# A change to a kernel

A Trainium2 kernel in raw Bass for eight cores. Each change is traced through the code before it is run; then its result is given, and at the end why.

## The inputs

From the reference program:

~~~python
D_MODEL = 1024
BATCH = 8
SEQ = 2048
DEPTH = 2
DEC_BATCH = 128
DEC_SEQ = 1
PAST_LEN = 16384
D_MIX = D_MODEL
D_A = 3 * D_MIX // 8
D_C = 3 * D_MIX // 8
D_B = D_MIX - D_A - D_C
POOL_WINDOWS = (2, 4, 8, 16)
N_POOL_GROUPS = len(POOL_WINDOWS)
POOL_GROUP_DIM = D_B // N_POOL_GROUPS
POOL_STATE = max(POOL_WINDOWS) - 1
CONV_A_WIDTH = 31
CONV_C_WIDTH = 3
D_IN = 2 * D_A + D_B + 3 * D_C
D_FF = 4 * D_MODEL
D_PLE = 256
EPS = 1e-6
def setup_inputs(seed: int = 0) -> dict:
    key = jax.random.key(seed)
    ks = jax.random.split(key, 32)
    f32 = jnp.float32
    nrm = lambda k, shape, s: jax.random.normal(k, shape, f32) * s
    return {
        "x_prompt": nrm(ks[0], (BATCH, SEQ, D_MODEL), 1.0),
        "x_sample": nrm(ks[1], (DEC_BATCH, DEC_SEQ, D_MODEL), 1.0),
        "state_conv_a": nrm(ks[2], (DEPTH, DEC_BATCH, CONV_A_WIDTH - 1, D_A), 1.0),
        "state_pool": nrm(ks[3], (DEPTH, DEC_BATCH, POOL_STATE, D_B), 1.0),
        "state_conv_c": nrm(ks[4], (DEPTH, DEC_BATCH, CONV_C_WIDTH - 1, D_C), 1.0),
        "p_prompt": nrm(ks[5], (DEPTH, BATCH, SEQ, D_PLE), 1.0),
        "p_sample": nrm(ks[6], (DEPTH, DEC_BATCH, DEC_SEQ, D_PLE), 1.0),
        "norm_mix_g": 1.0 + nrm(ks[7], (DEPTH, D_MODEL), 0.05),
        "w_in": nrm(ks[8], (DEPTH, D_MODEL, D_IN), D_MODEL ** -0.5),
        "conv_a_w": nrm(ks[9], (DEPTH, CONV_A_WIDTH, D_A), CONV_A_WIDTH ** -0.5),
        "conv_a_b": nrm(ks[10], (DEPTH, D_A), 0.02),
        "ln_a_g": 1.0 + nrm(ks[11], (DEPTH, D_A), 0.05),
        "ln_a_b": nrm(ks[12], (DEPTH, D_A), 0.02),
        "pool_w": nrm(ks[13], (DEPTH, N_POOL_GROUPS, POOL_GROUP_DIM, POOL_GROUP_DIM), POOL_GROUP_DIM ** -0.5),
        "pool_scale": 1.0 + nrm(ks[14], (DEPTH, D_B), 0.1),
        "conv_c_w": nrm(ks[15], (DEPTH, CONV_C_WIDTH, D_C), CONV_C_WIDTH ** -0.5),
        "w_out": nrm(ks[16], (DEPTH, D_MIX, D_MODEL), D_MIX ** -0.5),
        "norm_mlp_g": 1.0 + nrm(ks[17], (DEPTH, D_MODEL), 0.05),
        "w_up": nrm(ks[18], (DEPTH, D_MODEL, D_FF), D_MODEL ** -0.5),
        "w_down": nrm(ks[19], (DEPTH, D_FF, D_MODEL), D_FF ** -0.5),
        "norm_ple_g": 1.0 + nrm(ks[20], (DEPTH, D_MODEL), 0.05),
        "w_ple_gate": nrm(ks[21], (DEPTH, D_MODEL, D_MODEL), D_MODEL ** -0.5),
        "w_ple_proj": nrm(ks[22], (DEPTH, D_PLE, D_MODEL), D_PLE ** -0.5),
        "final_norm_g": 1.0 + nrm(ks[23], (D_MODEL,), 0.05),
    }
~~~

## The kernel

This version passes the check below. Parts that the changes do not touch are left out, as marked.

~~~python
import numpy as np
from contextlib import ExitStack
import concourse.bass as bass
import concourse.mybir as mybir
from concourse.bass_utils import run_bass_kernel_spmd
F32 = mybir.dt.float32
BF16 = mybir.dt.bfloat16
ALU = mybir.AluOpType
AF = mybir.ActivationFunctionType
AX = mybir.AxisListType
NCORES = 8
D = 1024
# ... lines 13 to 15 left out
SEGW = 1040
# ... lines 17 to 20 left out
DEPTH = 2
EPS = 1e-6
WIN = (2, 4, 8, 16)
NSLOT = 8
NSQ = 3
NQ, NDM = 24, 5
# ... lines 27 to 29 left out
P_CAB, P_LNG, P_LNB, P_PSC, P_CCW, P_QB, P_QG, P_QH, NPARAM = 56, 62, 68, 74, 78, 96, 144, 192, 240
class Tile:
    def __init__(self, idx, seg, li, s0, ph, ns=0):
        self.idx, self.li, self.s0, self.ph, self.ns = idx, li, s0, ph, ns
        self.lo, self.wp = s0 * 128, ph * 128
        self.w, self.h0 = self.wp + ns, seg * 1024 + s0 * 128
SEG_TILES = [
    [Tile(0, 0, 0, 0, 4), Tile(1, 0, 1, 4, 4)],
    [Tile(2, 1, 0, 0, 3), Tile(3, 1, 1, 3, 3), Tile(4, 1, 2, 6, 2, NS_TOK)],
]
PASSES = [(l, seg) for l in range(DEPTH) for seg in range(2)]
LAST = len(PASSES) - 1
def phase_order(ph, n, tiles, s_tail=0, r_head=0):
# ... lines 43 to 50 left out
def pass_steps(n):
    l, seg = PASSES[n]
    tiles = SEG_TILES[seg]
    main = phase_order("out", 8, tiles, r_head=OUT_HEAD)
    main += phase_order("up", 32, tiles, r_head=UP_HEAD)
    for ph, m, t in phase_order("down", 8, tiles, s_tail=1):
# ... lines 57 to 62 left out
    after = [[] for _ in range(len(main) + 1)]
    def later(i, lag):
        cols = lag * 512
# ... lines 66 to 71 left out
    seen = {}
    for i, (ph, m, t) in enumerate(main):
        if ph in norm_of and (ph != "ple" or n == LAST):
# ... lines 75 to 90 left out
    nx = [(c, t) for t in norm_tiles(n) for c in range(8)]
# ... lines 92 to 97 left out
    after[ends] += [("norm", "nx", 0, t) for t in norm_tiles(n)]
# ... lines 99 to 106 left out
        out += extra
# ... lines 108 to 121 stand in the diff
    rows = [("np", "ple", c, t) for t in past for c in range(8)]
# ... lines 123 to 137 left out
    def inc(self, name, *key, by=1):
        self.now[name] = self.now.get(name, 0) + by
        self.made[(name,) + key] = self.now[name]
        return self.sem(name), by
    def dma(self, name, *key):
        return self.inc(name, *key, by=16)
# ... lines 144 to 148 left out
    def wait_ge(self, name, *key):
        v = self.marks.value((name,) + key)
        if self.past.get(name, 0) < v:
            self.eng.wait_ge(self.marks.sem(name), v)
            self.past[name] = v
def h_label(kind, n, c, t):
# ... lines 155 to 157 left out
        return "h", "down", n, c, t.idx
# ... lines 159 to 165 stand in the diff
        self.nc = bass.Bass("TRN2", target_bir_lowering=False)
        self.es = ExitStack()
        self.counted = counted
    def dram_in(self, name, shape):
        return self.nc.dram_tensor(name, list(shape), F32, kind="ExternalInput").ap()
    def dram_out(self, name, shape):
        return self.nc.dram_tensor(name, list(shape), F32, kind="ExternalOutput").ap()
    def sb(self, name, shape, dt):
        return self.es.enter_context(self.nc.sbuf_tensor(name, list(shape), dt))
    def declare(self):
        di, do = self.dram_in, self.dram_out
        self.xt = di("xt", [128, 8, TP])
        self.pt = di("pt", [DEPTH, 128, 2, TP])
        self.prm = di("prm", [128, NPARAM])
# ... lines 180 to 186 stand in the diff
            "w_in": di("w_in", [DEPTH, 17, 128, 1024]), "w_out": di("w_out", [DEPTH, 8, 128, 1024]),
# ... lines 188 to 200 left out
    def alloc(self):
        nc, sb = self.nc, self.sb
        self.M = Marks(nc, self.es, self.counted)
        self.H = sb("H", [128, 8, TP], F32)
        self.N = sb("N", [128, 8, SEGW], BF16)
        self.R = sb("R", [128, 32 * SEGW], BF16)
        self.HID = self.R[:, :].rearrange("p (c t) -> p c t", c=32)
        at = {"R": 0}
        def carve(home, shape, dt, lo=None):
            n = 1
            for s in shape:
                n *= s
            if lo is None:
                lo = at[home]
                at[home] = (lo + n * (4 if dt == F32 else 2) + 31) // 32 * 32
                assert at[home] <= 32 * SEGW * 2, (home, at[home])
            hi = lo + n * (4 if dt == F32 else 2)
            v = self.R[:, lo // 2:hi // 2]
            if dt == F32:
                v = v.bitcast(F32)
            if len(shape) == 2:
                v = v.rearrange("p (a b) -> p a b", a=shape[0])
# ... lines 223 to 235 stand in the diff
        self.V = carve("R", [10, 128], F32)
# ... lines 237 to 239 left out
        self.STU = carve("R", [2, 32], F32)
        self.STV = carve("R", [3, 18], F32)
        self.SCC = carve("R", [3, NS_TOK, 2], F32)
        self.FQ = [self.N[:, 4 + i // 2, (i % 2) * 512:(i % 2) * 512 + 512] for i in range(8)]
        self.PPL = self.N[:, 0:4, 0:512].rearrange("p i (k c) -> p i k c", k=4)
        self.WS = [sb("WS%d" % i, [128, 8, 128], BF16) for i in range(NSLOT)]
        self.DG = sb("DG", [128, NQ, NDM, 128], BF16)
# ... lines 247 to 250 left out
        self.WT = self.PT[:, :, :].rearrange("p c t -> p (c t)")[:, 0:NQ * NDM * 8 * 2].bitcast(F32)
# ... lines 252 to 256 left out
        self.PRM = sb("PRM", [128, NPARAM], F32)
        self.LNH = sb("LNH", [128, 12], F32)
        self.CST = sb("CST", [128, 8], F32)
        self.MSK = sb("MSK", [128, 16], F32)
        self.ONF = sb("ONF", [128, 128], F32)
        self.ONB = sb("ONB", [128, 128], BF16)
        self.BKF = sb("BKF", [128, 128], F32)
        self.BKB = sb("BKB", [128, 128], BF16)
        self.PW = sb("PW", [128, DEPTH, 2, 128], BF16)
        self.INVW = sb("INVW", [128, 2], F32)
        self.INVC = sb("INVC", [128, 2, 8, 2], F32)
        self.FIX = sb("FIX", [128, 8, 2], F32)
        self.RS = sb("RS", [128, SEGW], F32)
        self.ACC = self.RS[:, 0:512].rearrange("p (q m) -> p q m", q=4)
        self.SQ = [sb("SQ%d" % i, [128, 512], BF16) for i in range(NSQ)]
        stat = self.SQ[0][:, :].bitcast(F32)
        self.M2, self.RSTD = stat[:, 0:128], stat[:, 128:256]
        small = self.SQ[1][:, :].bitcast(F32)
        self.YAS = small[:, 0:48].rearrange("p (a b) -> p a b", a=3)
        self.TAS = small[:, 48:96].rearrange("p (a b) -> p a b", a=3)
# ... lines 277 to 283 stand in the diff
        self.bank_of = {}
# ... lines 285 to 291 stand in the diff
                i = len(of) % size
# ... lines 293 to 299 stand in the diff
                    sig(("glu", n, m, t.idx), ("glu", n, m, t.idx))
# ... lines 301 to 307 stand in the diff
                elif what == "gate":
# ... lines 309 to 319 left out
    def mix_order(self, n):
        seg = PASSES[n][1]
        tiles = SEG_TILES[seg]
# ... lines 323 to 325 left out
        if n == 0:
# ... lines 327 to 336 stand in the diff
        return self.UTW[n == 0][0:2]
# ... lines 338 to 354 left out
    def pe_program(self):
        nc, M = self.nc, self.M
        pe = Side(M, nc.tensor)
        holder, rest, slots, open_ = [None] * 8, list(range(8)), {}, {}
        def bank(key, freed_by, keep=False):
# ... lines 360 to 377 left out
        def project(key, freed_by, i, rhs, cols, order=range(8), k0=0):
# ... lines 379 to 385 left out
        def side_by_side(groups, rhs, cols, ks, part):
            for key, freed_by, i in groups if part != "last" else []:
                open_[key] = bank(key, freed_by)
            for at, k in enumerate(ks):
                moving = rhs(k)
                for key, freed_by, i in groups:
                    end = part != "first" and at == len(ks) - 1
                    ins = nc.tensor.matmul(open_[key][:, 0:cols], self.slot(i)[:, k, :], moving,
                                           start=(part != "last" and at == 0), stop=end)
                    if end:
                        ins.then_inc(*M.inc("mm", *key))
                        self.wdone[i] = key
        def sums(kind, n, c, t):
            at = self.sum_count.get((kind, n, t.idx), 0)
            self.sum_count[(kind, n, t.idx)] = at + 1
            if at == 0:
                if kind == "mlp":
                    freed_by = "lnv", kind, n, t.idx
                elif kind == "fin" or n == LAST and kind == "nx":
                    freed_by = "fo", kind, n, 7, t.idx
                else:
                    freed_by = "n", kind, n, 7, t.idx
                bank(("ss", kind, n, t.idx), freed_by, keep=True)
            pb = self.PB[self.bank_of[("ss", kind, n, t.idx)]]
            added = kind in POOLED and n >= 0
            if added:
                pe.wait_ge("pooled", kind, n, c, t.idx)
# ... lines 413 to 419 stand in the diff
        def give_back(kind, n, t):
            rest.append(self.bank_of[("ss", kind, n, t.idx)])
# ... lines 422 to 427 stand in the diff
            elif what in ("nm", "np") and m == 7:
                give_back(kind, n - 1, t)
            elif what == "a":
# ... lines 431 to 436 stand in the diff
            elif what == "u":
                us = [(("u", n, i, t.idx), ("us", n, i, t.idx), weight("w_in", n, 6 + i)) for i in range(2 if n == 0 else 0)]
# ... lines 439 to 454 stand in the diff
                for dm in range(NDM):
# ... lines 456 to 458 left out
        def ln_sums(n, g):
            if g == 0:
# ... lines 461 to 475 stand in the diff
                ins = nc.tensor.matmul(self.PB[self.bank_of[("ln_q", n)]][:, 0:128], self.BKB[:], self.YSQ[:, q, :],
# ... lines 477 to 490 left out
        def pool_map(n, tiles):
            for i in range(2):
                for t in tiles:
                    pb = bank(("pool", n, i, t.idx), ("mix_b", n, i, t.idx))
# ... lines 495 to 501 stand in the diff
                for t in SEG_TILES[PASSES[n][1]]:
                    gate(n, m, t, False)
        def mixing(n, seg):
            tiles = SEG_TILES[seg]
# ... lines 506 to 537 left out
        def out_rows(n, t):
            def rows(k):
                if k < 3:
                    pe.wait_ge("mix_a%d" % k, n)
                    if t.ns:
                        pe.wait_ge("mix_as", n, k)
                elif k < 5:
# ... lines 545 to 551 stand in the diff
            def groups(tile):
# ... lines 553 to 558 left out
                        side_by_side(groups(tile), out_rows(n, tile), tile.w, MIX_ORDER[:5], "first")
                side_by_side(groups(t), out_rows(n, t), t.w, MIX_ORDER[5:], "last")
            elif m == 0:
                side_by_side(groups(t), out_rows(n, t), t.w, MIX_ORDER, "all")
        def up(n, m, t):
            def rows(k):
                pe.wait_ge("np", n, k, t.idx)
                return self.N[:, k, t.lo:t.lo + t.w]
# ... lines 567 to 586 left out
            def rows(k):
                pe.wait_ge("n", "ple", n, k, t.idx)
                return self.NP[:, k, t.lo:t.lo + t.w]
# ... lines 590 to 633 left out
        for n, (l, seg) in enumerate(PASSES):
# ... lines 635 to 642 left out
    def act_program(self):
        nc, M = self.nc, self.M
        act = Side(M, nc.scalar)
        def psum(*key):
            act.wait_ge("mm", *key)
            return self.PB[self.bank_of[key]]
        def ring(bufs, of, key):
            i, held = of[key]
            if held is not None:
# ... lines 652 to 658 stand in the diff
            r = self.root(kind, n, t)
            act.wait_ge("sum", kind, n, self.sum_end[(kind, n, t.idx)], t.idx)
            pb = self.PB[self.bank_of[("ss", kind, n, t.idx)]]
            nc.scalar.activation(r, pb[:, 0:t.w], AF.Ln, bias=self.CST[:, 0:1]).then_inc(*M.inc("lnv", kind, n, t.idx))
            act.wait_ge("lnv", kind, n, t.idx)
            nc.scalar.activation(r, r, AF.Exp, scale=-1.0 if kind == "mlp" else -0.5).then_inc(*M.inc("rs", kind, n, t.idx))
        warmed = [0]
        def warm(func):
            if warmed[0]:
                act.wait_ge("warm", warmed[0])
            warmed[0] += 1
            nc.scalar.activation(self.CST[:, 4:5], self.CST[:, 1:2], func).then_inc(*M.inc("warm", warmed[0]))
        def u_copy(n, i, t):
            pb = psum("u", n, i, t.idx)
            ins = nc.scalar.copy(self.u_rows(n)[i][:, t.s0:t.s0 + t.ph, 2:130], pb[:, 0:t.wp].rearrange("p (s m) -> p s m", s=t.ph))
# ... lines 674 to 688 stand in the diff
            for q in range(j * 8, j * 8 + 8):
                ins = nc.scalar.activation(self.YQ[:, q, :], self.YQ[:, q, :], AF.Identity, bias=self.col(P_QH + l * 24 + q),
                                           scale=self.col(P_QG + l * 24 + q))
# ... lines 692 to 695 left out
            nc.scalar.activation(self.T[:], self.YQ[:, j * 8:j * 8 + 8, :], AF.Tanh).then_inc(*M.inc("th", n, j))
# ... lines 697 to 708 left out
        def mixing(n, l, seg):
            for what, j, t in self.mix_order(n):
# ... lines 711 to 714 left out
                elif what == "c":
                    cc = ring(self.SIG, self.sig_of, ("cc", n, j, t.idx))
                    nc.scalar.copy(cc[:, 0:t.w], psum("cc", n, j, t.idx)[:, 0:t.w]).then_inc(*M.inc("cc", n, j, t.idx))
                elif what == "gate":
# ... lines 719 to 724 stand in the diff
                    silu_samples(n, l)
# ... lines 726 to 732 stand in the diff
                square(kind, n, m, t)
            elif what == "norm":
                inverse(kind, n, t)
            elif what == "out":
                act.wait_ge("h", "out", n, m, t.idx)
                nc.scalar.activation(self.N[:, m, t.lo:t.lo + t.w], self.H[:, m, t.h0:t.h0 + t.w], AF.Copy,
                                     scale=self.gain("mlp", n, m)).then_inc(*M.inc("np", n, m, t.idx))
            elif what == "up":
# ... lines 741 to 743 left out
                pb = self.PB[self.bank_of[("up", n, m, t.idx)]]
# ... lines 745 to 761 stand in the diff
                    s = ring(self.SIG, self.sig_of, ("glu", n, m, t.idx))
                    nc.scalar.activation(s[:, 0:t.w], pb[:, 0:t.w], AF.Tanh, scale=0.5).then_inc(*M.inc("sg", n, m, t.idx))
                elif what == "u":
# ... lines 765 to 770 stand in the diff
    def dve_program(self):
        nc, M = self.nc, self.M
        dve = Side(M, nc.vector)
        def psum(*key):
            dve.wait_ge("mm", *key)
            return self.PB[self.bank_of[key]]
# ... lines 777 to 785 left out
        def normed(kind, n, c, t):
            buf = self.N if kind == "nx" else self.NP
            if kind == "nx":
                dve.wait_ge(*h_label(kind, n, c, t))
# ... lines 790 to 805 stand in the diff
            dve.wait_ge("sg", n, j, t.idx)
            av = psum("av", n, j, t.idx)
            if PASSES[n][1] == 1:
                nc.vector.scalar_tensor_tensor(
                    self.STA[:, j, t.s0 * 4:(t.s0 + t.ph) * 4].rearrange("p (s m) -> p s m", s=t.ph),
                    s[:, 0:t.wp].rearrange("p (s m) -> p s m", s=t.ph)[:, :, 124:128], 1.0,
                    av[:, 0:t.wp].rearrange("p (s m) -> p s m", s=t.ph)[:, :, 124:128], op0=ALU.add, op1=ALU.mult)
# ... lines 813 to 820 stand in the diff
            chained(nc.vector.scalar_tensor_tensor(self.YAS[:, j, :], self.STA[:, j, 32:48], self.CAWT[:, j, 30:31],
# ... lines 822 to 862 left out
        def samples_centred(n):
            dve.wait_ge("m2_s", n)
            mean = psum("ln_ss", n)[:, 0:16]
            nc.vector.scalar_tensor_tensor(self.LNS[:, 1, :], psum("ln_qs", n)[:, 0:16], float(D) / DA, self.LNS[:, 0, :],
                                           op0=ALU.mult, op1=ALU.subtract).then_inc(*M.inc("var_s", n))
# ... lines 868 to 873 left out
                                    ).then_inc(*M.inc("xn_s", n))
# ... lines 875 to 894 stand in the diff
                chained(ins)
                chained(nc.vector.tensor_tensor(self.FIX[:], sums[:, :, 2:4], self.INVC[:, i, :, :], op=ALU.mult))
                ins = nc.vector.tensor_tensor(out[:, :, 0:2], self.FIX[:], u[:, :, 2:4], op=ALU.subtract)
            ins.then_inc(*M.inc("pld", n, i))
# ... lines 899 to 906 left out
        def conv_c(n, l, seg, j):
# ... lines 908 to 920 left out
            if seg == 1:
# ... lines 922 to 925 left out
                ins = nc.vector.scalar_tensor_tensor(a, v0, w0, a, op0=ALU.mult, op1=ALU.add)
# ... lines 927 to 933 stand in the diff
            g = self.SIG[self.sig_of[("ple", n, m, t.idx)][0]][:, 0:t.w]
# ... lines 935 to 939 left out
            nc.vector.scalar_tensor_tensor(h, g, 0.5, h, op0=ALU.mult, op1=ALU.add).then_inc(*M.inc("h", "ple", n, m, t.idx))
# ... lines 941 to 944 left out
        def mixing(n, l, seg):
# ... lines 946 to 954 stand in the diff
                if n > 0 and g < len(SEG_TILES[1 - seg]):
# ... lines 956 to 963 stand in the diff
# ... lines 964 to 974 left out
# ... lines 975 to 980 stand in the diff
            for t in tiles[1:]:
# ... lines 982 to 1035 left out
        nc.vector.tensor_scalar(self.PRM[:, P_QG:NPARAM], self.PRM[:, P_QG:NPARAM], 0.5, None, op0=ALU.mult).then_inc(*M.inc("halves"))
        past(0, 0)
        for n, (l, seg) in enumerate(PASSES):
            if n > 0:
                past(n, seg)
            for what, kind, m, t in A_STEPS[n]:
# ... lines 1042 to 1054 left out
                if n == 0 and what == "nm" and m == 7 and t is SEG_TILES[0][0]:
                    dve.wait_ge("blk_in")
                    chained(nc.vector.tensor_scalar(self.MSK[:], self.MSK[:], 0.5, None, op0=ALU.mult))
                    nc.vector.tensor_scalar(self.BKB[:], self.BKF[:], 1.0 / D, None, op0=ALU.mult)
# ... lines 1059 to 1066 stand in the diff
    def pool_program(self):
        nc, M = self.nc, self.M
        pool = Side(M, nc.gpsimd)
        count = [0]
        def load(i):
            name, n, at = self.worder[i]
            if i >= NSLOT:
                pool.wait_ge("mm", *self.wdone[i - NSLOT])
            k = 4 if name == "w_pp" else 8
            nc.gpsimd.dma_start(out=self.WS[i % NSLOT][:, 0:k, :],
                                in_=self.wd[name][PASSES[n][0], at].rearrange("p (k n) -> p k n", k=k)
                                ).then_inc(*M.dma("w%d" % (i % NSLOT), i))
# ... lines 1079 to 1115 left out
            nc.gpsimd.tensor_copy(t4[0:64, :, 2:130], t2[0:64, :, 2:130]).then_inc(*M.inc("tw", n, i))
        def add_conv(n):
            pool.wait_ge("yq", n, 1)
            chained(nc.gpsimd.tensor_tensor(self.ACC, self.YQ[:, 0:4, :], self.YQ[:, 4:8, :], op=ALU.add))
            for g in (2, 3):
                pool.wait_ge("yq", n, g)
                chained(nc.gpsimd.tensor_tensor(self.ACC, self.ACC, self.YQ[:, g * 4:g * 4 + 4, :], op=ALU.add))
            pool.wait_ge("yq", n, 4)
            nc.gpsimd.tensor_tensor(self.ACC, self.ACC, self.YQ[:, 16:20, :], op=ALU.add).then_inc(*M.inc("ln_acc", n))
# ... lines 1125 to 1139 left out
        for n in range(LAST + 1):
            behind = 0
            for what, kind, m, t in STEPS[n]:
                if what in ("out", "up"):
# ... lines 1144 to 1156 stand in the diff
        begin = [self.worder.index(("w_in", n, 6)) for n in range(LAST + 1)]
        for i in range(NSLOT, len(self.worder)):
            name, n, at = self.worder[i]
            if name == "w_down" and at == 24:
                load_p(n)
            if name == "w_down" and at == 8 and n == LAST:
                pool.wait_ge("mm", "up", n, 31, SEG_TILES[PASSES[n][1]][-1].idx)
                for k in range(4):
                    nc.gpsimd.dma_start(out=self.PPL[:, k, :, :], in_=self.wd["w_pp"][PASSES[n][0], k].rearrange("p (k n) -> p k n", k=4)
# ... lines 1166 to 1171 stand in the diff
                if i == self.worder.index(("w_in", conv, 11)) + NSLOT:
# ... lines 1173 to 1176 left out
    def sp_program(self):
# ... lines 1178 to 1193 stand in the diff
            sp.wait_ge("ym", n, j)
# ... lines 1195 to 1201 stand in the diff
            nc.sync.dma_start(out=self.npp[l], in_=self.STU[:, :, 0:16]).then_inc(*M.dma("so_out", n, 2))
            nc.sync.dma_start(out=self.npn[l], in_=self.STU[:, :, 16:32]).then_inc(*M.dma("so_out", n, 3))
            sp.wait_ge("stv", n, 2)
# ... lines 1205 to 1215 stand in the diff
            if seg == 1:
                sp.wait_ge("mm", "down", n - 1, 7, SEG_TILES[0][-1].idx)
                nc.sync.dma_start(out=self.SCC[:], in_=self.scct[l]).then_inc(*M.dma("st_in", n))
# ... lines 1219 to 1226 stand in the diff
                nc.sync.dma_start(out=self.nap[l], in_=self.STA[:, :, 0:32]).then_inc(*M.dma("so_out", n, 0))
                nc.sync.dma_start(out=self.nan[l], in_=self.STA[:, :, 32:48]).then_inc(*M.dma("so_out", n, 1))
            for j in range(3):
                shuffle_back(n, j)
            if n == 0:
                sp.wait_ge("mm", "cb", 0, 2, SEG_TILES[0][-1].idx)
# ... lines 1233 to 1302 left out
    prm = np.concatenate([chunks(norm_mix_g, 8), chunks(norm_mlp_g, 8), chunks(norm_ple_g, 8), chunks(f(final_norm_g)[None], 8),
                          chunks(conv_a_b, 3), chunks(ln_a_g, 3), chunks(ln_a_b, 3), chunks(pool_scale, 2),
                          chunks(f(conv_c_w).reshape(DEPTH * 3, DC), 3), blocks(conv_a_b), blocks(ln_a_g), blocks(ln_a_b)], axis=1)
# ... lines 1306 to 1342 left out
    def rows(a):
        a = np.asarray(a).transpose(0, 3, 2, 1)
        return a.reshape(DEPTH, a.shape[1], -1)
# ... lines 1346 to 1358 left out
~~~

## The check

Each version is built for the chip and then run in the instruction-level simulator with its race detector on. The run must end, and the outputs must be finite and agree with the reference within bounds. A version can fail by a data race, a semaphore race, a deadlock, NaN or inf, wrong values, a read of memory that it has not written, or a refusal by the build. The simulator fills memory that was never written with NaN and refuses most reads of bytes that still belong to an earlier tile.

## Change 1, to the kernel above

~~~diff
--- before.py
+++ after.py
@@ -108,14 +108,16 @@
     return out, after[-1]
 def first_steps():
     t_a, t_b = SEG_TILES[0]
-    def squares(t):
-        return [("sq", "nx", c, t) for c in range(8)]
+    def sq(t, *cs):
+        return [("sq", "nx", c, t) for c in cs]
+    def sums(t, *cs):
+        return [("sum", "nx", c, t) for c in cs]
     def rest(t):
-        return [("sum", "nx", c, t) for c in range(8)] + [("norm", "nx", 0, t)] + [("nm", "nx", c, t) for c in range(8)]
-    out = [s for c in range(8) for s in (("sq", "nx", c, t_a), ("sum", "nx", c, t_a))] + rest(t_a)[8:]
-    out += [("u", "", i, t_a) for i in range(2)] + [("a", "", 0, t_a)] + squares(t_b)[:NSQ] + [("a", "", j, t_a) for j in (1, 2)]
-    out += [s for c in range(8) for s in ([("sq", "nx", c, t_b)] if c >= NSQ else []) + [("sum", "nx", c, t_b)]] + rest(t_b)[8:]
-    return out + [("u", "", i, t_b) for i in range(2)] + [("a", "", j, t_b) for j in range(3)]
+        return [("norm", "nx", 0, t)] + [("nm", "nx", c, t) for c in range(8)]
+    out = [s for c in range(8) for s in sq(t_a, c) + sums(t_a, c)] + rest(t_a)
+    out += [("u", "", i, t_a) for i in range(2)] + [("a", "", 0, t_a)] + sq(t_b, 0, 1) + [("a", "", 1, t_a)] + sq(t_b, 2, 3, 4)
+    out += [("a", "", 2, t_a)] + sq(t_b, 5, 6, 7) + sums(t_b, *range(8)) + rest(t_b)
+    return out + [("a", "", j, t_b) for j in range(3)] + [("u", "", i, t_b) for i in range(2)]
 def later_steps(n):
     tiles, past = SEG_TILES[PASSES[n][1]], SEG_TILES[PASSES[n - 1][1]]
     out = [("u", "", 0, t) for t in tiles] + TAIL[n - 1] + [("u", "", 1, t) for t in tiles]
@@ -159,7 +161,7 @@
     if kind == "fin":
         return "h", "ple", n, c, t.idx
     if n + 1 <= 1:
-        return ("x_in%d" % c, t.idx) if t.idx == 0 else ("x_in_t%d" % t.idx,)
+        return ("x_in%d_t%d" % (c, t.idx),) if t.idx < 2 else ("x_in_t%d" % t.idx,)
     return "h", "ple", n - 1, c, t.idx
 class Builder:
     def __init__(self, counted):
@@ -180,7 +182,7 @@
         self.caw = di("caw", [128, DEPTH, 3, 31])
         self.wt = di("wt", [DEPTH, 128, NQ * NDM * 8])
         self.blk = di("blk", [128, 128]); self.msk = di("msk", [128, 16])
-        self.gd = self.nc.dram_tensor("gd", [LAST + 1, 3, 128 * 1024], BF16).ap()
+        self.gd = self.nc.dram_tensor("gd", [LAST + 1, 3, 128 * 8 * 132], BF16).ap()
         self.yd = self.nc.dram_tensor("yd", [LAST + 1, 3, 128 * 1024], BF16).ap()
         self.pw = di("pw", [128, DEPTH, 2, 128])
         self.wd = {
@@ -223,13 +225,14 @@
             if len(shape) == 3:
                 v = v.rearrange("p (a b c) -> p a b c", a=shape[0], b=shape[1])
             return v
-        self.MIX = carve("R", [8, SEGW], BF16)
+        self.GLU = carve("R", [3, 8, 132], BF16)
+        early = at["R"] = self.mix_at(8) * 2
         self.NP = carve("R", [8, SEGW], BF16)
         sums = at["R"]
-        early = 8 * SEGW * 2
         self.UTW = {first: [carve("R", [8, 130], F32, lo=(early if first else sums) + i * 4160) for i in range(4)]
                     for first in (True, False)}
         self.YQ = carve("R", [NQ, 128], F32)
+        self.XQ = [carve("R", [512], BF16, lo=sums + i * 1024) for i in range(12)]
         self.YM = carve("R", [NQ, 128], BF16, lo=at["R"])
         self.YSQ = carve("R", [NQ, 128], BF16)
         self.GQ = carve("R", [NQ, 4 + 128], BF16, lo=at["R"])
@@ -277,7 +280,7 @@
         self.LNS = small[:, 128:160].rearrange("p (a b) -> p a b", a=2)
         self.SMT = small[:, 160:192].rearrange("p (a b) -> p a b", a=2)
         self.YSS = self.SQ[1][:, 384:432].rearrange("p (a b) -> p a b", a=3)
-        self.GC = sb("GC", [128, NQ, 4], BF16)
+        self.GC = sb("GC", [128, 3, 8, 4], BF16)
         self.VC = sb("VC", [128, 3, 2], F32)
         self.UC = sb("UC", [128, 2, 8, 2], F32)
         self.PB = [self.es.enter_context(nc.psum_tensor("pb%d" % i, [128, 512], F32)) for i in range(8)]
@@ -285,7 +288,7 @@
         self.worder, self.wdone = [], {}
         self.rings()
     def rings(self):
-        self.sig_of, self.sq_of, self.fin_of = {}, {}, {}
+        self.sig_of, self.sq_of, self.fin_of, self.first_of = {}, {}, {}, {}
         def ring(of, size):
             held = [None] * size
             def put(key, freed_by):
@@ -293,7 +296,7 @@
                 of[key] = (i, held[i])
                 held[i] = freed_by
             return put
-        sig, sq, fin = ring(self.sig_of, 2), ring(self.sq_of, NSQ), ring(self.fin_of, 8)
+        sig, sq, fin, first = ring(self.sig_of, 2), ring(self.sq_of, NSQ), ring(self.fin_of, 8), ring(self.first_of, 12)
         for n, (l, seg) in enumerate(PASSES):
             for what, kind, m, t in A_STEPS[n]:
                 if what == "a":
@@ -301,7 +304,7 @@
                 elif what == "gate":
                     sig(("ple", n - 1, m, t.idx), ("h", "ple", n - 1, m, t.idx))
                 elif what == "sq":
-                    sq((kind, n - 1, m, t.idx), ("sum", kind, n - 1, m, t.idx))
+                    first((kind, n - 1, m, t.idx), ("sum", kind, n - 1, m, t.idx))
             for what, j, t in self.mix_order(n):
                 if what == "c":
                     sig(("cc", n, j, t.idx), ("v", n, j, t.idx))
@@ -327,10 +330,15 @@
             out[4:4] = [("c", 0, t) for t in tiles]
             out += [("ln", 0, None), ("silu", 0, None)]
         else:
-            out += [("c", 0, tiles[0]), ("ln", 0, None)] + [("c", 0, t) for t in tiles[1:]] + [("silu", 0, None)]
+            out += [("c", 0, tiles[0]), ("ln", 0, None)] + [("c", 0, t) for t in tiles[1:]]
+            out += ([("ln_s", 0, None)] if seg else []) + [("silu", 0, None)]
         out += [("c", 1, tiles[0]), ("silu", 1, None)] + [("c", 1, t) for t in tiles[1:]] + [("silu", 2, None)]
         out += [("silu_s", 0, None)] if seg else []
         return out + [("c", 2, t) for t in tiles] + [("pool", 0, None)] + gates(2, 3, 4, 5)
+    def mix_at(self, k):
+        return k * SEGW if k < 3 else 3 * 8 * 132 + (k - 3) * SEGW
+    def mix(self, k):
+        return self.R[:, self.mix_at(k):self.mix_at(k) + SEGW]
     def slot(self, i):
         return self.WS[i % NSLOT] if i >= 0 else self.WX[-1 - i]
     def u_rows(self, n):
@@ -413,7 +421,10 @@
             else:
                 pe.wait_ge("sq", kind, n, c, t.idx)
             key = (kind, n, c, t.idx)
-            q = self.FQ[self.fin_of[key][0]] if kind == "fin" else self.SQ[self.sq_of[key][0]]
+            if n < 0:
+                q = self.XQ[self.first_of[key][0]]
+            else:
+                q = self.FQ[self.fin_of[key][0]] if kind == "fin" else self.SQ[self.sq_of[key][0]]
             nc.tensor.matmul(pb[:, 0:t.w], self.ONB[:], q[:, 0:t.w],
                              start=(at == 0), stop=(at == 7 or added)).then_inc(*M.inc("sum", kind, n, c, t.idx))
             self.sum_end[(kind, n, t.idx)] = c
@@ -422,6 +433,11 @@
         def mix_rows(n, t):
             pe.wait_ge("n", "nx", n - 1, 7, t.idx)
             return lambda k: self.N[:, k, t.lo:t.lo + t.w]
+        def fresh_rows(t):
+            def rows(k):
+                pe.wait_ge("n", "nx", -1, k, t.idx)
+                return self.N[:, k, t.lo:t.lo + t.w]
+            return rows
         def a_step(n, what, kind, m, t):
             if what == "sum":
                 sums(kind, n - 1, m, t)
@@ -431,6 +447,9 @@
                 sg, sv = weight("w_in", n, 3 + m), weight("w_in", n, m)
                 ag = ("ag", n, m, t.idx), ("sg", n, m, t.idx), sg
                 av = ("av", n, m, t.idx), ("glu", n, m, t.idx), sv
+                if n == 0 and m == 0 and t is SEG_TILES[0][1]:
+                    side_by_side([ag, av], fresh_rows(t), t.w, range(8), "all")
+                    return
                 rhs = mix_rows(n, t)
                 project(*ag, rhs, t.w)
                 project(*av, rhs, t.w)
@@ -439,16 +458,12 @@
                 if n > 0:
                     project(("u", n, m, t.idx), ("us", n, m, t.idx), weight("w_in", n, 6 + m), mix_rows(n, t), t.w)
                 elif m == 0:
-                    def rows(k):
-                        pe.wait_ge("n", "nx", n - 1, k, t.idx)
-                        return self.N[:, k, t.lo:t.lo + t.w]
-                    side_by_side(us, rows, t.w, range(8), "all")
+                    side_by_side(us, fresh_rows(t), t.w, range(8), "all")
             elif what == "gate":
                 gate(n - 1, m, t, False)
         def conv(n, g):
             pb = bank(("conv", n, g), ("yq", n, g))
             pe.wait_ge("diag", PASSES[n][0], g // 2)
-            pe.wait_ge("glu_past", n)
             pe.wait_ge("gq%d" % (g // 2), n)
             for a in range(4):
                 q = g * 4 + a
@@ -461,15 +476,11 @@
                 bank(("ln_s", n), ("xm", n, 2), keep=True)
                 bank(("ln_q", n), ("var", n), keep=True)
             pe.wait_ge("ysq", n, g)
-            if n > 0 and g == 5:
+            if g == 5:
                 pe.wait_ge("ln_acc", n)
-            rows = [self.YQ[:, q, :] for q in range(g * 4, g * 4 + 4)]
-            if n > 0:
-                rows = [self.ACC[:, a, :] for a in range(4)] + rows if g == 5 else []
-            for a, row in enumerate(rows):
-                ins = nc.tensor.matmul(self.PB[self.bank_of[("ln_s", n)]][:, 0:128], self.BKF[:], row,
-                                       start=(a == 0 and (n > 0 or g == 0)), stop=(g == 5 and a == len(rows) - 1))
-            if g == 5:
+                for a in range(8):
+                    row = self.ACC[:, a, :] if a < 4 else self.YQ[:, 16 + a, :]
+                    ins = nc.tensor.matmul(self.PB[self.bank_of[("ln_s", n)]][:, 0:128], self.BKF[:], row, start=(a == 0), stop=(a == 7))
                 ins.then_inc(*M.inc("mm", "ln_s", n))
             for a in range(4):
                 q = g * 4 + a
@@ -495,7 +506,7 @@
                     pe.wait_ge("pld", n, i)
                     if t.ns:
                         pe.wait_ge("pls", n, i)
-                    nc.tensor.matmul(pb[:, 0:t.w], self.PW[:, PASSES[n][0], i, :], self.MIX[:, 3 + i, t.lo:t.lo + t.w],
+                    nc.tensor.matmul(pb[:, 0:t.w], self.PW[:, PASSES[n][0], i, :], self.mix(3 + i)[:, t.lo:t.lo + t.w],
                                      start=True, stop=True).then_inc(*M.inc("mm", "pool", n, i, t.idx))
         def gates(n, *ms):
             for m in ms if n >= 0 else []:
@@ -545,7 +556,7 @@
                     pe.wait_ge("mix_b", n, k - 3, t.idx)
                 else:
                     pe.wait_ge("mix_c", n, k - 5, t.idx)
-                return self.MIX[:, k, t.lo:t.lo + t.w]
+                return self.mix(k)[:, t.lo:t.lo + t.w]
             return rows
         def out(n, m, t):
             tiles = SEG_TILES[PASSES[n][1]]
@@ -652,7 +663,10 @@
                 act.wait_ge(*held)
             return bufs[i]
         def square(kind, n, c, t):
-            q = ring(*((self.FQ, self.fin_of) if kind == "fin" else (self.SQ, self.sq_of)), (kind, n, c, t.idx))
+            if n < 0:
+                q = ring(self.XQ, self.first_of, (kind, n, c, t.idx))
+            else:
+                q = ring(*((self.FQ, self.fin_of) if kind == "fin" else (self.SQ, self.sq_of)), (kind, n, c, t.idx))
             act.wait_ge(*h_label(kind, n, c, t))
             nc.scalar.activation(q[:, 0:t.w], self.H[:, c, t.h0:t.h0 + t.w], AF.Square).then_inc(*M.inc("sq", kind, n, c, t.idx))
         def inverse(kind, n, t):
@@ -674,15 +688,21 @@
             if t.ns:
                 ins = nc.scalar.copy(self.STU[:, i, 16:32], pb[:, t.wp:t.w])
             ins.then_inc(*M.inc("us", n, i, t.idx))
+        def ln_root(n, sfx, rstd):
+            act.wait_ge("var" + sfx, n)
+            nc.scalar.activation(rstd, rstd, AF.Ln, bias=self.CST[:, 0:1]).then_inc(*M.inc("lnvar" + sfx, n))
+            act.wait_ge("lnvar" + sfx, n)
+            nc.scalar.activation(rstd, rstd, AF.Exp, scale=-0.5).then_inc(*M.inc("rstd" + sfx, n))
         def ln(n, seg):
             warm(AF.Ln)
-            for sfx, bank, m2, rstd, cols in (("", "ln_s", self.M2, self.RSTD, 128),
-                                              ("_s", "ln_ss", self.LNS[:, 0, :], self.LNS[:, 1, :], 16))[:1 + seg]:
-                nc.scalar.activation(m2, psum(bank, n)[:, 0:cols], AF.Square).then_inc(*M.inc("m2" + sfx, n))
-                act.wait_ge("var" + sfx, n)
-                nc.scalar.activation(rstd, rstd, AF.Ln, bias=self.CST[:, 0:1]).then_inc(*M.inc("lnvar" + sfx, n))
-                act.wait_ge("lnvar" + sfx, n)
-                nc.scalar.activation(rstd, rstd, AF.Exp, scale=-0.5).then_inc(*M.inc("rstd" + sfx, n))
+            nc.scalar.activation(self.M2, psum("ln_s", n)[:, 0:128], AF.Square).then_inc(*M.inc("m2", n))
+            ln_root(n, "", self.RSTD)
+            if seg == 1:
+                nc.scalar.activation(self.LNS[:, 0, :], psum("ln_ss", n)[:, 0:16], AF.Square).then_inc(*M.inc("m2_s", n))
+            else:
+                warm(AF.Tanh)
+        def ln_samples(n):
+            ln_root(n, "_s", self.LNS[:, 1, :])
             warm(AF.Tanh)
         def silu(n, l, j):
             act.wait_ge("xn", n, j)
@@ -719,6 +739,8 @@
                     ple_tanh(n - 1, j, t)
                 elif what == "ln":
                     ln(n, seg)
+                elif what == "ln_s":
+                    ln_samples(n)
                 elif what == "silu":
                     silu(n, l, j)
                 elif what == "silu_s":
@@ -726,7 +748,7 @@
                 elif what == "pool":
                     for i in range(2):
                         for tt in SEG_TILES[seg]:
-                            nc.scalar.activation(self.MIX[:, 3 + i, tt.lo:tt.lo + tt.w], psum("pool", n, i, tt.idx)[:, 0:tt.w],
+                            nc.scalar.activation(self.mix(3 + i)[:, tt.lo:tt.lo + tt.w], psum("pool", n, i, tt.idx)[:, 0:tt.w],
                                                  AF.Copy, scale=self.col(P_PSC + l * 2 + i)).then_inc(*M.inc("mix_b", n, i, tt.idx))
         def step(n, what, kind, m, t):
             if what == "sq":
@@ -745,17 +767,21 @@
                 nc.scalar.activation(self.HID[:, m, t.lo:t.lo + t.w], pb[:, 0:t.w], AF.Square).then_inc(*M.inc("hid", n, m, t.idx))
             elif what in ("ple", "gate"):
                 ple_tanh(n if what == "ple" else n - 1, m, t)
-        act.wait_ge("prm_in")
+        t = SEG_TILES[0][0]
+        for c in range(1, 8, 2):
+            nc.scalar.dma_start(out=self.H[:, c, t.h0:t.h0 + t.w], in_=self.xt[:, c, t.h0:t.h0 + t.w]).then_inc(*M.dma("x_in%d_t0" % c))
+        nc.scalar.dma_start(out=self.PRM[:], in_=self.prm).then_inc(*M.dma("prm_in"))
         act.wait_ge("consts")
         nc.scalar.activation(self.CST[:, 2:3], self.CST[:, 1:2], AF.Ln).then_inc(*M.inc("table"))
-        act.wait_ge("halves")
         for n, (l, seg) in enumerate(PASSES):
             for what, kind, m, t in A_STEPS[n]:
                 if what == "sq":
                     square(kind, n - 1, m, t)
                 elif what == "norm":
+                    if n == 0 and t.li:
+                        warm(AF.Ln)
                     inverse(kind, n - 1, t)
-                    if n > 0 and t is SEG_TILES[PASSES[n - 1][1]][-1]:
+                    if n == 0 or t is SEG_TILES[PASSES[n - 1][1]][-1]:
                         warm(AF.Tanh)
                 elif what == "a":
                     pb = psum("ag", n, m, t.idx)
@@ -765,6 +791,8 @@
                     u_copy(n, m, t)
                 elif what == "gate":
                     ple_tanh(n - 1, m, t)
+            if n == 0:
+                act.wait_ge("halves")
             mixing(n, l, seg)
             for s in STEPS[n] + (TAIL[n] if n == LAST else []):
                 step(n, *s)
@@ -790,16 +818,18 @@
             scaled(kind, n, c, t, buf[:, c, t.lo:t.lo + t.w]).then_inc(*M.inc("n", kind, n, c, t.idx))
         def final(kind, n, c, t):
             scaled(kind, n, c, t, self.H[:, c, t.h0:t.h0 + t.w]).then_inc(*M.inc("fo", kind, n, c, t.idx))
-        def build_diag(l, j):
-            nc.vector.tensor_tensor(self.DG[:, j * 8:j * 8 + 8, :, :].rearrange("p q d (r c) -> p (q d r) c", c=16),
-                                    self.MSK[:].unsqueeze(1).broadcast_to([128, 320, 16]),
-                                    self.WT[:, j * 320:j * 320 + 320].unsqueeze(2).broadcast_to([128, 320, 16]), op=ALU.mult
-                                    ).then_inc(*M.inc("diag", l, j))
+        def build_diag(l, j, half=None):
+            q, nq = (j * 8, 8) if half is None else (j * 8 + 4 * half, 4)
+            ins = nc.vector.tensor_tensor(self.DG[:, q:q + nq, :, :].rearrange("p q d (r c) -> p (q d r) c", c=16),
+                                          self.MSK[:].unsqueeze(1).broadcast_to([128, nq * 40, 16]),
+                                          self.WT[:, q * 40:(q + nq) * 40].unsqueeze(2).broadcast_to([128, nq * 40, 16]), op=ALU.mult)
+            if half != 0:
+                ins.then_inc(*M.inc("diag", l, j))
         def past(n, seg):
             if seg == 0:
-                ins = nc.vector.memset(self.GQ[:, :, 0:4], 0.0)
+                ins = nc.vector.memset(self.GLU[:, :, :, 0:4], 0.0)
             else:
-                ins = nc.vector.tensor_copy(self.GQ[:, :, 0:4], self.GC[:])
+                ins = nc.vector.tensor_copy(self.GLU[:, :, :, 0:4], self.GC[:])
             ins.then_inc(*M.inc("glu_past", n))
         def glu(n, j, t):
             s = self.SIG[self.sig_of[("glu", n, j, t.idx)][0]]
@@ -813,8 +843,9 @@
             if t.ns:
                 nc.vector.scalar_tensor_tensor(self.STA[:, j, 32:48], s[:, t.wp:t.w], 1.0, av[:, t.wp:t.w],
                                                op0=ALU.add, op1=ALU.mult)
-            nc.vector.scalar_tensor_tensor(self.MIX[:, j, t.lo:t.lo + t.wp], s[:, 0:t.wp], 1.0, av[:, 0:t.wp],
-                                           op0=ALU.add, op1=ALU.mult).then_inc(*M.inc("glu", n, j, t.idx))
+            nc.vector.scalar_tensor_tensor(self.GLU[:, j, t.s0:t.s0 + t.ph, 4:132], s[:, 0:t.wp].rearrange("p (s m) -> p s m", s=t.ph), 1.0,
+                                           av[:, 0:t.wp].rearrange("p (s m) -> p s m", s=t.ph), op0=ALU.add, op1=ALU.mult
+                                           ).then_inc(*M.inc("glu", n, j, t.idx))
         def states(n, l, j):
             dve.wait_ge("glu", n, j, SEG_TILES[1][-1].idx)
             chained(nc.vector.tensor_scalar(self.STA[:, j, :], self.STA[:, j, :], 0.5, None, op0=ALU.mult))
@@ -875,20 +906,20 @@
         def samples_gated(n):
             for j in range(3):
                 dve.wait_ge("th_s", n, j)
-                nc.vector.scalar_tensor_tensor(self.MIX[:, j, 1024:1040], self.TAS[:, j, :], 1.0, self.YAS[:, j, :],
+                nc.vector.scalar_tensor_tensor(self.mix(j)[:, 1024:1040], self.TAS[:, j, :], 1.0, self.YAS[:, j, :],
                                                op0=ALU.add, op1=ALU.mult).then_inc(*M.inc("mix_as", n, j))
         def pool_samples(n):
             for i in range(2):
                 dve.wait_ge("us", n, i, SEG_TILES[1][-1].idx)
                 chained(nc.vector.tensor_tensor(self.SMT[:, 0, :], self.SSS[:, i, :], self.STU[:, i, 16:32], op=ALU.add))
-                nc.vector.scalar_tensor_tensor(self.MIX[:, 3 + i, 1024:1040], self.SMT[:, 0, :], self.INVW[:, i:i + 1], self.STU[:, i, 16:32],
+                nc.vector.scalar_tensor_tensor(self.mix(3 + i)[:, 1024:1040], self.SMT[:, 0, :], self.INVW[:, i:i + 1], self.STU[:, i, 16:32],
                                                op0=ALU.mult, op1=ALU.subtract).then_inc(*M.inc("pls", n, i))
                 dve.wait_ge("pls", n, i)
         def window_means(n, seg, i):
             u = self.u_rows(n)[i]
             dve.wait_ge("tw", n, i)
             sums = self.window_rows(n)[1]
-            out = self.MIX[:, 3 + i, 0:1024].rearrange("p (s m) -> p s m", s=8)
+            out = self.mix(3 + i)[:, 0:1024].rearrange("p (s m) -> p s m", s=8)
             ins = nc.vector.scalar_tensor_tensor(out, sums[:, :, 2:130], self.INVW[:, i:i + 1], u[:, :, 2:130],
                                                  op0=ALU.mult, op1=ALU.subtract)
             if seg == 0:
@@ -927,7 +958,7 @@
             chained(ins)
             for t in SEG_TILES[seg]:
                 cb = psum("cb", n, j, t.idx)
-                nc.vector.tensor_tensor(self.MIX[:, 5 + j, t.lo:t.lo + t.w], cb[:, 0:t.w], self.RS[:, t.lo:t.lo + t.w], op=ALU.mult
+                nc.vector.tensor_tensor(self.mix(5 + j)[:, t.lo:t.lo + t.w], cb[:, 0:t.w], self.RS[:, t.lo:t.lo + t.w], op=ALU.mult
                                         ).then_inc(*M.inc("mix_c", n, j, t.idx))
             dve.wait_ge("mix_c", n, j, SEG_TILES[seg][-1].idx)
         def gated_ple(n, m, t):
@@ -946,9 +977,8 @@
             tiles = SEG_TILES[seg]
             for g in range(6):
                 if g == 4 and seg == 0:
-                    for j in range(3):
-                        dve.wait_ge("gq%d" % j, n)
-                    nc.vector.tensor_copy(self.GC[:], self.GQ[:, :, 128:132]).then_inc(*M.inc("gc", n))
+                    dve.wait_ge("glu", n, 2, tiles[-1].idx)
+                    nc.vector.tensor_copy(self.GC[:], self.GLU[:, :, :, 128:132]).then_inc(*M.inc("gc", n))
                 if g == 0 and n > 0:
                     dve.wait_ge("pld", n, 0)
                 conv_out(n, l, g)
@@ -956,8 +986,8 @@
                     gated_ple(n - 1, 1, SEG_TILES[1 - seg][g])
                 if seg == 1 and g == 4:
                     states(n, l, 2)
-                if n == 0 and g in (1, 3):
-                    window_means(n, seg, 1 if g == 1 else 0)
+                if n == 0 and g == 3:
+                    window_means(n, seg, 1)
             if seg == 0:
                 dve.wait_ge("gc", n)
             gated_x(n, 0, tiles[0])
@@ -975,6 +1005,8 @@
             if seg == 1:
                 pool_samples(n)
             conv_c(n, l, seg, 0)
+            if n == 0:
+                window_means(n, seg, 0)
             gated_a(n, 0)
             gated_x(n, 1, tiles[0])
             gated_a(n, 1)
@@ -1059,8 +1091,12 @@
                     chained(nc.vector.tensor_scalar(self.BKF[:], self.BKF[:], 1.0 / DA, None, op0=ALU.mult))
                     nc.vector.tensor_copy(self.CST[:, 3:4], self.CST[:, 1:2]).then_inc(*M.inc("blocks"))
                     dve.wait_ge("wt_in", 0)
-                    for j in range(3):
-                        build_diag(0, j)
+                    build_diag(0, 0)
+                if n == 0 and what == "a" and (m, t.li) in ((0, 0), (0, 1), (1, 1)):
+                    if t.li == 0:
+                        build_diag(0, 1)
+                    else:
+                        build_diag(0, 2, m)
             mixing(n, l, seg)
             for s in STEPS[n] + (TAIL[n] if n == LAST else []):
                 step(n, *s)
@@ -1144,13 +1180,10 @@
                     behind = max(behind, self.worder.index(("w_" + what, n, m)) + NSLOT)
                 elif what == "sq" and kind in POOLED:
                     added.setdefault(behind, []).append((kind, n, m, t))
-        load(0)
-        load(1)
-        pool.wait_ge("x_in7", 0)
-        for i in range(2, NSLOT):
+        pool.wait_ge("x_in0_t0")
+        for i in range(NSLOT):
             load(i)
         nc.gpsimd.dma_start(out=self.PW[:], in_=self.pw).then_inc(*M.dma("pw_in"))
-        pool.wait_ge("x_in_t1")
         for at in (11, 14, 8, 12, 15, 9, 13, 16, 10):
             nc.gpsimd.dma_start(out=self.WX[at - 8], in_=self.wd["w_in"][0, at].rearrange("p (k n) -> p k n", k=8)
                                 ).then_inc(*M.dma("wx%d" % (at - 8)))
@@ -1166,6 +1199,9 @@
                                         ).then_inc(*M.dma("last_pp"))
             if i - 10 in begin:
                 windows(begin.index(i - 10), 1)
+                if i - 10 == begin[0]:
+                    pool.wait_ge("tw", 0, 1)
+                    add_conv(0)
             if i - 14 in begin:
                 windows(begin.index(i - 14), 0)
             for conv in range(1, LAST + 1):
@@ -1178,16 +1214,17 @@
         nc, M = self.nc, self.M
         sp = Side(M, nc.sync)
         def load_x(t):
-            for c in range(8):
+            for c in range(0, 8, 1 if t.idx else 2):
                 nc.sync.dma_start(out=self.H[:, c, t.h0:t.h0 + t.w], in_=self.xt[:, c, t.h0:t.h0 + t.w]
-                                  ).then_inc(*(M.dma("x_in%d" % c, t.idx) if t.idx == 0 else M.dma("x_in_t%d" % t.idx)))
+                                  ).then_inc(*(M.dma("x_in%d_t%d" % (c, t.idx)) if t.idx < 2 else M.dma("x_in_t%d" % t.idx)))
         def shuffle_out(n, j):
+            sp.wait_ge("glu_past", n)
             sp.wait_ge("glu", n, j, SEG_TILES[PASSES[n][1]][-1].idx)
             nc.sync.dma_start(out=self.gd[n, j].rearrange("(s p m) -> p s m", s=8, p=128),
-                              in_=self.MIX[:, j, 0:1024].rearrange("p (s m) -> p s m", s=8)).then_inc(*M.dma("gd%d" % j, n))
+                              in_=self.GLU[:, j, :, :]).then_inc(*M.dma("gd%d" % j, n))
         def shuffle_in(n, j):
             sp.wait_ge("gd%d" % j, n)
-            nc.sync.dma_start(out=self.GQ[:, j * 8:j * 8 + 8, 4:132], in_=self.gd[n, j].rearrange("(p q m) -> p q m", p=128, q=8)
+            nc.sync.dma_start(out=self.GQ[:, j * 8:j * 8 + 8, :], in_=self.gd[n, j].rearrange("(p q m) -> p q m", p=128, q=8)
                               ).then_inc(*M.dma("gq%d" % j, n))
         def shuffle_back(n, j):
             yd = self.yd[n, j]
@@ -1195,7 +1232,7 @@
             nc.sync.dma_start(out=yd.rearrange("(p q m) -> p q m", p=128, q=8), in_=self.YM[:, j * 8:j * 8 + 8, :]
                               ).then_inc(*M.dma("yd", n, j))
             sp.wait_ge("yd", n, j)
-            nc.sync.dma_start(out=self.MIX[:, j, 0:1024].rearrange("p (s m) -> p s m", s=8),
+            nc.sync.dma_start(out=self.mix(j)[:, 0:1024].rearrange("p (s m) -> p s m", s=8),
                               in_=yd.rearrange("(s p m) -> p s m", s=8, p=128)).then_inc(*M.dma("mix_a%d" % j, n))
         def new_states(n, l):
             sp.wait_ge("stu", n, 1)
@@ -1205,11 +1242,9 @@
             sp.wait_ge("v", n, 2, SEG_TILES[1][-1].idx)
             nc.sync.dma_start(out=self.ncp[l], in_=self.STV[:, :, 0:2]).then_inc(*M.dma("so_out", n, 4))
             nc.sync.dma_start(out=self.ncn[l], in_=self.STV[:, :, 2:18]).then_inc(*M.dma("so_out", n))
-        nc.sync.dma_start(out=self.PRM[:], in_=self.prm).then_inc(*M.dma("prm_in"))
+        load_x(SEG_TILES[0][0])
         nc.sync.dma_start(out=self.BKF[:], in_=self.blk).then_inc(*M.dma("blk_in"))
         nc.sync.dma_start(out=self.MSK[:], in_=self.msk).then_inc(*M.dma("blk_in"))
-        load_x(SEG_TILES[0][0])
-        sp.wait_ge("x_in7", 0)
         nc.sync.dma_start(out=self.WT, in_=self.wt[0]).then_inc(*M.dma("wt_in", 0))
         load_x(SEG_TILES[0][1])
         for n, (l, seg) in enumerate(PASSES):
@@ -1219,8 +1254,8 @@
             shuffle_out(n, 0)
             shuffle_out(n, 1)
             shuffle_in(n, 0)
+            shuffle_in(n, 1)
             shuffle_out(n, 2)
-            shuffle_in(n, 1)
             shuffle_in(n, 2)
             if seg == 1:
                 sp.wait_ge("ya_s", n, 2)
~~~

### Trace

1. Hunks in order.
- `first_steps`: new order, with t_b squares spread between the `a` steps, all t_b sums later, and `u` of t_b last.
- `h_label`, `load_x`: tiles 0 and 1 get semaphores `x_in%d_t%d`. ACT loads the odd chunks of tile 0 and PRM.
- `alloc`: GLU [3,8,132] replaces the first three MIX rows. `mix(k)` views R. NP, UTW, YQ, YSQ and GQ move up, and XQ (12 × 1024 bytes) lies over YQ. GC becomes [3,8,4], `gd` 128·8·132.
- Rings: A-step squares go to `first_of`.
- `mix_order`, `ln`: sample root split out as `ln_s`.
- PE: `fresh_rows`, side-by-side `a` 0 on t_b, `glu_past` wait dropped, `ln_s` through ACC in every pass.
- ACT: `prm_in` wait dropped, `halves` wait moved, extra warms.
- DVE: diag in parts, past columns and GC on GLU, `window_means` moved in pass 0.
- Pool: fewer waits, `add_conv(0)`. SP: 132-column shuffles, new order.

2. Layout. GLU is 3·8·132 = 3168 elements, 6336 bytes. `mix_at(8)` = 3168 + 5·1040 = 8368, so NP starts at byte 16736 and `sums` is 33376. The early UTW is 4·4160 bytes from 16736 and ends at 33376. YQ is 33376..45664, YSQ/YM ends at 51808, GQ at 58144. XQ ends at 45664, exactly YQ's end. Later carves shift by at most 96 bytes; lines 237 to 239 are left out, so the R total cannot be formed.

3. Do GLU and mix rows 0..2 collide? `mix(1)` is 1040..2080, touching the tail of GLU row 0 (to 1056) and GLU row 1. Its writer, `shuffle_back`, waits on `ym`. Before it, SP has waited on all three `gd` semaphores in `shuffle_in`, so those reads are complete. The other GLU reader, `tensor_copy(self.GC[:], self.GLU[:, :, :, 128:132])`, is closed on DVE by `dve.wait_ge("gc", n)` ahead of the gated work. `mix(3)` starts at 3168, clear of GLU.

4. Do the past columns survive the shuffle? `gd` is s, p, m with m = 132, read back as p, q, m with 8·132 per partition. The flat row s·128+p equals p'·8+q, so each row carries its own four columns. GC takes columns 128..131, the last four inputs per s, and is copied to 0..3. `sp.wait_ge("glu_past", n)` orders memset or copy before the DMA. PE's dropped `glu_past` wait is covered through `gq`, since the whole GQ row comes from the DMA.

5. `past(n)` now writes R bytes 0..6336 instead of GQ, in HID rows 0..3. It follows the whole of `STEPS[n - 1]` on DVE, whose residual adds consume the `down` matmuls. On that order, HID reads are over.

6. XQ ring by hand: t_a c = 0..7 take 0..7; t_b c = 0..3 take 8..11; c = 4..7 retake 0..3, waiting on t_a sums 0..3, which PE issues earlier. YQ overwrites XQ only after the t_b norm, which waits on sum 7. `square` and `sums` look up `first_of` only for n < 0, but `rings` files every A-step square there. Would a square in `A_STEPS[n]` for n > 0 miss its key? The TAIL contents are left out, so that stays open.

7. Loads. SP issues c = 0,2,4,6 and ACT 1,3,5,7 of tile 0, and each chunk has its own semaphore that `h_label` names. Pool waits on `x_in0_t0`, which SP signals. ACT's first PRM read comes after `halves`, which DVE produces from PRM. DVE's own wait on `prm_in` is in left-out lines; the name and count are unchanged.

8. PE at t_b, `a` 0. `[ag, av]` are triples of key, free label and slot, as `side_by_side` unpacks. Each k waits on `"n", "nx", -1, k`. DVE gives these without needing that matmul. Both groups end at k = 7, with increments and `wdone`.

9. ACC in pass 0. Weights 6,7,3,0,4,1,5,2 are indices 0..7, so `begin[0]` is 0. At i = 10 Pool runs `windows(0, 1)`, then `add_conv(0)`, waiting up to `yq` 4. DVE needs `tw` 1 at g = 3, already made. `tw` 0 comes at i = 14, and its DVE consumer has moved behind `conv_c` 0. That removes the cycle that the old place at g = 3 would have made. PE at g = 5 waits on `ln_acc`, which needs only `yq` 4. ACC covers q 0..19 and `self.YQ[:, 16 + a, :]` gives 20..23. ACC lies in RS, which holds no norm roots before `yq` in pass 0. The place of `pool_map` in PE's mixing is left out.

10. Diag. Half slices are 4·40 = 160 rows, matching `nq * 40`. The increments come for j = 0, 1, 2 in order, the last on the second half. Both halves are DVE instructions in one strict FIFO queue, as the Trainium skill's TensorE page gives it for VectorE.

11. `ln_s`: ACT makes `m2_s`, then copies `c` of the other tiles, then waits on `var_s`. The third SIG use waits on `v` of tile 0, which `gated_x(n, 0, tiles[0])` provides earlier on DVE. The remaining DVE lines and the bank holders are left out, so a cycle is not shown.

12. NP's shift deserves its own question. NP row c used to lie exactly on HID row 8+c; now it is 48 elements later. Writing tile 2's NP columns 0..384 touches HID columns 48..432, which includes tile 3's first 48. For n < LAST the `np` rows follow every `down` on DVE. For LAST, `ple` is in the main steps, and the place of its norm against the last `down` of the next tile is in left-out lines 75 to 90. If `np` of one tile precedes that matmul, the result is a race; printed lines do not show that it does.

13. Tables and copies. `warm(AF.Ln)` before the t_b root, and Tanh after each root in pass 0, change no data beyond `CST[:, 4:5]`, ordered by `warm`.

14. Weighing. No printed line gives a certain failure. The open places are the NP shift in the last pass (race), the ring key of step 6 (build) and the `ln_s` order (hang). The riskiest new access is the `mix(j)` write over GLU, closed by `sp.wait_ge("gd%d" % j, n)` and `dve.wait_ge("gc", n)`. The forecast is a pass, with a data race in the shifted NP rows as the main alternative.

Verdict before the run: it passes the check (chance of passing: 60 in 100).

### Result

The version passed the check.

## Why change 1 passed

A near version failed with a data race:

~~~text
RaceCondition: Serialization hazard (Pool instruction with Q7 core 0 reading SBUF partitions 64-79 then Pool instruction with Q7 core 4 reading SBUF partitions 64-79): the earlier instruction is Pool instruction #34 and engine Pool is only synchronized with Pool instructions through #33 when the current instruction issues; two Q7 cores both reading, or both writing, the same 16 SBUF partitions at the same time can corrupt data and hang the Pool engine (seen on trn2 hardware). Make the Pool engine wait for the earlier instruction's completion before it issues the current one.
Earlier instruction:
[cut]
~~~

From that version to this one:

~~~diff
--- before.py
+++ after.py
@@ -1201,4 +1201,5 @@
                 windows(begin.index(i - 10), 1)
                 if i - 10 == begin[0]:
+                    pool.wait_ge("tw", 0, 1)
                     add_conv(0)
             if i - 14 in begin:
~~~

The tight place is the Pool queue in pass 0, where the change puts `add_conv(0)` directly after `windows(begin.index(i - 10), 1)`. The line that holds it is `pool.wait_ge("tw", 0, 1)`.

The near version lacks only that line. Its message names Pool instruction #34, whose core 0 reads partitions 64-79, against one whose core 4 reads the same partitions, with Pool synchronized only through #33. Cores are counted from the operand's start partition. Core 0 on 64-79 therefore means an operand starting at 64, and core 4 means one starting at 0.

The second is likely the first add of `add_conv`, which reads `YQ` on all partitions. The first is likely an upper-half operation inside `windows`, in left-out lines; the printed tail is `t4[0:64, :, 2:130]`, which starts at 0 and carries the `tw` increment. Since the one added line waits on `tw`, #34 is issued no later than the copy that carries it. `pool.wait_ge("yq", n, 1)` waits on DVE, whose printed `tw` wait in `window_means` comes only at g = 3, so it does not cover these Pool instructions.

The rule comes from the message: two cores may not both read, or both write, the same 16 partitions at once; it names partitions and no addresses. The skill's GPSIMD page adds that consecutive Pool instructions are no barrier between cores.

Before the change `add_conv(0)` is not printed at this place; the calls for later passes are left out.

The trace in hindsight. No step decided the real risk. Step 9 came nearest: it placed `add_conv(0)` right after `windows(0, 1)` at i = 10, but checked only for a cycle, the rows that `ACC` covers and the earlier use of RS, and passed over `pool.wait_ge("tw", 0, 1)` and the Q7 cores.

Step 1 is false in "Pool: fewer waits": the hunks remove two (`x_in7`, `x_in_t1`) and add two (`x_in0_t0`, `tw`).

Step 3 is incomplete where it names `shuffle_back` as the writer over GLU: `samples_gated` on DVE also writes `self.mix(j)[:, 1024:1040]`, which lies over GLU for each j. Step 5 gives the span of GLU as the span written: the past columns themselves end at byte 6080, in HID row 2.

The recounted numbers of steps 2, 6, 9, 10 and 12 hold. The doubts left open in step 6 (ring key), step 11 (`ln_s` order) and step 12 (shifted NP rows) rested on left-out lines. The pass shows none of them fails in the simulator; on a chip they are not run.

To carry over. When a change puts a Pool compute instruction on all partitions right after Pool work whose operands may start at partition 64, look for a wait on that Pool work's own completion or an explicit drain between the two; a wait on another engine's semaphore does not supply it unless that engine waited for the work, itself or through other engines.
